# A change to a kernel

A Trainium2 kernel in raw Bass. Each change is traced through the code before it is run; then its result is given, and at the end why.

## The inputs

From the reference program:

~~~python
D_MODEL = 1024
BATCH = 1
SEQ = 512
DEPTH = 1
CHUNK = 64
D_RNN = 1024
RNN_BLOCKS = 16
RNN_BLOCK_DIM = D_RNN // RNN_BLOCKS
CONV_WIDTH = 4
LRU_C = 8.0
N_HEADS = 16
N_KV_HEADS = 4
HEAD_DIM = 64
D_ATTN = N_HEADS * HEAD_DIM
D_KV = N_KV_HEADS * HEAD_DIM
IDX_HEADS = 8
IDX_DIM = 64
TOPK_MAX = 256
D_FF = 4 * D_MODEL
N_BRANCHES = 2
EPS = 1e-6
SPLITS = (D_RNN, D_RNN, D_ATTN, D_KV, D_KV, IDX_HEADS * IDX_DIM, IDX_DIM, IDX_HEADS, N_BRANCHES * D_MODEL)
D_IN = D_RNN + D_RNN + D_ATTN + D_KV + D_KV + IDX_HEADS * IDX_DIM + IDX_DIM + IDX_HEADS + N_BRANCHES * D_MODEL
MEM_LEN = 256
GLA_HEADS = 4
GLA_DK = 64
GLA_DV = 128
GLA_RANK = 16
GLA_TAU = 16.0
GLA_CHUNK = 64
SWA_HEADS = 8
SWA_KV_HEADS = 2
SWA_DH = 64
WINDOW = 128
REL_BUCKETS = 32
REL_MAX_DIST = 128
CROSS_HEADS = 4
CROSS_DH = D_MODEL // CROSS_HEADS
D_FF_2 = 2816
CONV_WIDTH_2 = 3
GLA_KW = GLA_HEADS * GLA_DK
GLA_VW = GLA_HEADS * GLA_DV
SWA_QW = SWA_HEADS * SWA_DH
SWA_KVW = SWA_KV_HEADS * SWA_DH
def setup_inputs(seed=0):
    out = dict(first_inputs(seed))
    for name, value in second_inputs(seed + 1).items():
        if name != "x":
            out[name + "_2"] = value
    return out
def setup_inputs(seed=0):
    import zlib
    import numpy as np
    out = dict(_drawn_inputs(seed))
    spreads = {}
    factors = {'norm1_w': 3.591,
     'rg_ba': 8.0,
     'rg_bx': 8.0,
     'q_norm_w': 8.0,
     'k_norm_w': 8.0,
     'idx_k_norm_w': 6.307,
     'gate_b': 8.0,
     'norm2_w': 2.814,
     'norm_mix_2': 4.761,
     'b_alpha_2': 3.636,
     'gla_gain_2': 8.0,
     'sinks_2': 45.048,
     'norm_cross_2': 8.0,
     'norm_mem_2': 8.0,
     'norm_ffn_2': 15.76,
     'conv_b_2': 32.405,
     'norm_final_2': 8.076}
    for name, (base, spread) in spreads.items():
        noise = np.random.default_rng([zlib.crc32(name.encode()), seed]).standard_normal(out[name].shape)
        drawn = base * np.exp(spread * noise) if base else spread * noise
        out[name] = __import__('jax').numpy.asarray(drawn.astype(out[name].dtype))
    for name, factor in factors.items():
        out[name] = (out[name] * factor).astype(out[name].dtype)
    return out
~~~

## The kernel

This version passes the check below. Parts that the changes do not touch are left out, as marked.

~~~python
from contextlib import ExitStack
import numpy as np
import concourse.bass as bass
from concourse import mybir
F32 = mybir.dt.float32
F32R = mybir.dt.float32r
BF16 = mybir.dt.bfloat16
I32 = mybir.dt.int32
ALU = mybir.AluOpType
ACT = mybir.ActivationFunctionType
AX = mybir.AxisListType.X
ds = bass.ds
P = 128
T = 512
# ... lines 15 to 17 left out
MEM = 256
# ... lines 19 to 35 left out
J_MEM = 172
J_OC = 188
# ... lines 38 to 73 left out
def build(nc, w_all, x_t, mem_t, vecs, consts, sel_c, rg_w, consts2, row_table, out):
    with ExitStack() as ctx:
        def sb(name, shape, dt=F32):
            return ctx.enter_context(nc.sbuf_tensor(name, shape, dt))
        def sem(name):
            return ctx.enter_context(nc.semaphore(name))
# ... lines 80 to 82 left out
        a_hi = sb("a_hi", [P, KT, T], F32R)
        a_lo = sb("a_lo", [P, KT, T], F32R)
# ... lines 85 to 88 left out
        ident = cst[:, 0:P]
# ... lines 90 to 103 left out
        arena = sb("arena", [P, 38, T])
        x = arena[:, 30:38, :]
        def tiles(i, n=1):
            return arena[:, i:i + n, :]
# ... lines 108 to 122 left out
        gate = arena[:, 19, :]
# ... lines 124 to 128 left out
        rg = [arena[:, 0, :], arena[:, 1, :]]
        rc = [arena[:, 2, :], arena[:, 3, :]]
        rr = [arena[:, 4, :], arena[:, 5, :]]
        ri = [arena[:, 6, :], arena[:, 7, :]]
        ra = [arena[:, 36, :], arena[:, 37, :]]
        rt = [arena[:, 8, :], arena[:, 19, :]]
# ... lines 135 to 141 left out
        g_qd = tiles(19, 4)
        g_ki = tiles(23, 2)
        g_ke = tiles(25, 2).rearrange("p a b -> p (a b)").rearrange("p (t c) -> p t c", c=256)
        g_bc = tiles(27, 2)
        g_e = arena[:, 29, :]
        g_vt = [arena[:, i, :].rearrange("p (t c) -> p t c", c=P) for i in (27, 28, 29, 0)]
        g_st = flat(tiles(4, 4)).rearrange("p (a n c) -> p a n c", a=2, c=P)
        g_at = [arena[:, i, :] for i in (1, 2, 3, 12)]
        g_o = tiles(23, 4)
        s_kz = tiles(2, 2)
        s_vz = tiles(17, 2).rearrange("p g (t c) -> p g t c", c=P)
        s_bias = flat(tiles(4, 4)).rearrange("p (h c) -> p h c", c=256)
        s_toep = flat(tiles(19, 4)).rearrange("p (h c) -> p h c", c=256)
        s_p = [flat(tiles(i, 2)).rearrange("p (n c) -> p n c", c=256) for i in (19, 21)]
        s_pt = [flat(tiles(i, 2)).rearrange("p (n c) -> p n c", c=P) for i in (27, 0)]
        s_y = tiles(13, 4)
        row_sb = arena[:, 29, :]
        c_q = tiles(0, 8)
# ... lines 160 to 166 stand in the diff
        f_u = [flat(tiles(i, 2))[:, 0:PAD + T] for i in (0, 2)]
        f_c = [arena[:, 4, :], arena[:, 5, :]]
        f_s = arena[:, 6, :]
        f_h = arena[:, 7, :]
        o_out = tiles(8, 8)
        job_ps = [ctx.enter_context(nc.psum_tensor(f"job{i}", [P, T], F32)) for i in range(2)]
        s_ps = [ctx.enter_context(nc.psum_tensor(f"score{i}", [P, T], F32)) for i in range(3)]
        t_ps = [ctx.enter_context(nc.psum_tensor(f"turn{i}", [P, T], F32)) for i in range(2)]
        o_ps = ctx.enter_context(nc.psum_tensor("o", [P, T], F32))
        rnn_ps = ((s_ps[0], s_ps[1]), (s_ps[2], o_ps))
        sums = o_ps[:, 0:P].rearrange("p (t c) -> p t c", c=32)
        raw_landed = [sem(f"raw_landed{i}") for i in range(SLOTS)]
        x_landed = [sem(f"x_landed{i}") for i in range(4)]
        SEMS = {}
        def s(name):
            if name not in SEMS:
                SEMS[name] = sem(name)
            return SEMS[name]
# ... lines 185 to 192 left out
        def _(sp):
# ... lines 194 to 197 left out
            with sp.Fori(1, J_END // SLOTS) as i:
# ... lines 199 to 203 left out
        def _(pool):
            nc.gpsimd.memset(rbuf[:], 0.0).then_inc(s("zeroed"), 1)
            with pool.Fori(0, J_END // SLOTS) as i:
# ... lines 207 to 226 left out
        def _(pe):
            mm, tp = nc.tensor.matmul, nc.tensor.transpose
            def block_of(k, kts, hi, lo, n=T, last=7, pieces=False):
                sl, ps = k % SLOTS, job_ps[k % 2]
                for kt in kts:
# ... lines 232 to 234 left out
                    mm(ps[:, 0:n], w_hi[:, sl, c], hi[:, kt, 0:n], start=kt == 0, stop=False)
                    mm(ps[:, 0:n], w_hi[:, sl, c], lo[:, kt, 0:n], start=False, stop=False)
                    ins = mm(ps[:, 0:n], w_lo[:, sl, c], hi[:, kt, 0:n], start=False, stop=kt == last)
# ... lines 238 to 240 left out
            def open_job(k, m=0):
                if not early(k, m):
                    pe.wait_ge(s("lo_ready"), m * (4 * PIECES) + (k + 1) * PIECES)
                if not (isinstance(m, int) and k + 4 * m < 2):
                    pe.wait_ge(s("job_taken"), 4 * m + (k - 1))
            def job(k, hi, lo, m=0, n=T, last=7, tiles_ready=None):
                open_job(k, m)
                if tiles_ready is None:
                    block_of(k, range(last + 1), hi, lo, n, last, early(k, m)).then_inc(s("job_done"), 1)
                    return
                counts, base = tiles_ready
                for kt in range(last + 1):
                    pe.wait_ge(counts, base + kt + 1)
                    ins = block_of(k, [kt], hi, lo, n, last, early(k, m))
                ins.then_inc(s("job_done"), 1)
            def sum_stat(src, col, rhs):
                for t in range(QT):
                    ins = mm(sums[:, t, col:col + 2], src[:, t * P:t * P + P], rhs, start=True, stop=True)
                return ins
            def turn_stat(c):
                pe.wait_ge(s("st_inv"), c + 1)
                for t in range(QT):
                    ins = tp(s_ps[2][:, t * P:t * P + P], rbuf[:, t, :], ident)
                ins.then_inc(s("st_turn"), 1)
            def spread(t, ps):
                return mm(ps, sel[:, t, :], row[0:SEL_ROWS, :], start=True, stop=True)
# ... lines 267 to 269 left out
            def norm_spread(c, k=None, hi=None, lo=None, n=T):
# ... lines 271 to 277 left out
                spread(0, t_ps[0][:]).then_inc(s("norm_spread"), 1)
                if k is not None:
                    block_of(k, range(6, 8), hi, lo, n, 7, early(k, 0)).then_inc(s("job_done"), 1)
            job(J_IK, a_hi, a_lo, tiles_ready=(s("xlo_ready"), 0))
# ... lines 282 to 284 left out
            job(J_IQ + 1, a_hi, a_lo)
            pe.wait_ge(s("qk_sq"), 1)
            sum_stat(sq[:, 0], 0, halves).then_inc(s("st_sum"), 1)
            job(J_IQ + 2, a_hi, a_lo)
            turn_stat(1)
            for t in range(QT):
                ins = tp(t_ps[1][:, t * P:t * P + P], p1[:, 0, t * P:t * P + P], ident)
            ins.then_inc(s("iw_turned"), 1)
            pe.wait_ge(s("st_row"), 2)
            pe.wait_ge(s("rstd_ready"), 1)
            spread(0, t_ps[0][:]).then_inc(s("qk_spread"), 1)
            job(J_IQ + 3, a_hi, a_lo)
            job(J_K, a_hi, a_lo)
            job(J_K + 1, a_hi, a_lo)
            pe.wait_ge(s("ik_landed"), 16)
            pe.wait_ge(s("job_taken"), 5)
            for n in range(24):
# ... lines 302 to 304 left out
                mm(s_ps[n % 3][:, 0:P * (t + 1)], p1[:, J_IQ + h // 2, t * P:t * P + P],
                   ikz[:, h % 2, 0:P * (t + 1)], start=True, stop=True).then_inc(s("idx_mm"), 1)
            job(J_V, a_hi, a_lo)
            job(J_V + 1, a_hi, a_lo)
            pe.wait_ge(s("qk_sq"), 2)
            sum_stat(sq[:, 1], 0, halves).then_inc(s("qk_sum"), 1)
            with pe.Fori(0, 2) as i:
                for k in range(4):
                    job(J_Q + k, a_hi, a_lo, m=i)
                    pe.wait_ge(s("qk_sq"), 4 * i + (k + 3))
                    for t in range(QT):
                        ins = mm(o_ps[:, ds(i * 8 + (t * 32 + 2 * k + 2), 2)], sq[:, k % 2, t * P:t * P + P],
                                 halves, start=True, stop=True)
                    ins.then_inc(s("qk_sum"), 1)
            turn_v = [t_ps[0], t_ps[1]]
            pe.wait_ge(s("iw_ready"), 1)
            for c in range(2):
                for t in range(QT):
                    ins = tp(turn_v[c][:, t * P:t * P + P], p1[:, J_V + c, t * P:t * P + P], ident)
                ins.then_inc(s("v_turned"), 1)
            job(J_RNN, a_hi, a_lo)
            pe.wait_ge(s("qk_sq"), 11)
            sum_stat(sq[:, 0], 18, halves).then_inc(s("st_sum"), 1)
            job(J_RNN + 1, a_hi, a_lo)
# ... lines 329 to 331 left out
            for n in range(10):
                if n >= 4:
                    pe.wait_ge(s("qk_normed"), n - 3)
                spread(n, (t_ps + s_ps)[n % 4][:]).then_inc(s("qk_spread"), 1)
            def rnn_gates(u, i):
                pe.wait_ge(s("conv_done"), i * 2 + (u + 1))
                pe.wait_ge(s("rgw_landed"), (i + 1) * 16)
                for c in range(2):
                    ins = mm(rnn_ps[u][c][:], rgw[:, u, c * P:c * P + P], rc[u], start=True, stop=True)
                ins.then_inc(s("rnn_mm"), 1)
            def rnn_body(i, ahead):
                job(J_RNN + 2, a_hi, a_lo, m=i)
                job(J_RNN + 3, a_hi, a_lo, m=i)
                rnn_gates(0, i)
                if ahead:
                    job(J_RNN + 4, a_hi, a_lo, m=i)
                    rnn_gates(1, i)
                    job(J_RNN + 5, a_hi, a_lo, m=i)
            with pe.Fori(0, 3) as i:
# ... lines 351 to 353 left out
            def head(kvt, i, hh):
# ... lines 355 to 358 left out
                def scores(qt, ps):
                    w = P * (qt + 1)
                    mm(ps[:, 0:w], identb[:], keep[:, qt, 0:w], start=True, stop=False)
                    mm(ps[:, 0:w], q_now[:, u, qt * P:qt * P + P], kz[:, 2 * kvt + half, 0:w],
# ... lines 363 to 376 left out
                for kt in range(4):
                    ins = tp(t_ps[0][:, kt * P:kt * P + P], prob[:, 3, kt * P:kt * P + P], ident)
                ins.then_inc(s("att_turn"), 1)
                pe.wait_ge(s("att_prob"), m0 * 4 + (4 * n + 3))
                tp(t_ps[1][:, 0:P], prob[:, 0, 0:P], ident)
                for kt in range(2):
                    ins = tp(t_ps[1][:, P + kt * P:2 * P + kt * P], prob[:, 1, kt * P:kt * P + P], ident)
# ... lines 384 to 387 left out
                for kt in range(3):
                    ins = tp(t_ps[0][:, kt * P:kt * P + P], prob[:, 2, kt * P:kt * P + P], ident)
# ... lines 390 to 395 left out
                for kt in range(4):
                    ins = mm(o_ps[:, kt * P:T], vz[:, 2 * kvt + half, kt, :], prob_t[:, kt, kt * P:T],
# ... lines 398 to 403 left out
            for kvt in range(2):
                with pe.Fori(0, 2) as i:
                    for hh in range(4):
                        head(kvt, i, hh)
            def jobs8(k, hi, lo, m=0, tiles_ready=None, n=T, last=7):
                with pe.Fori(0, 2) as i:
                    for c in range(4):
                        job(k + c, hi, lo, m=i + m, n=n, last=last, tiles_ready=tiles_ready if c == 0 else None)
            jobs8(J_G1, a_hi, a_lo)
            jobs8(J_OA, b_hi, b_lo, tiles_ready=(s("ylo_ready"), 0))
            jobs8(J_OUT, a_hi, a_lo, tiles_ready=(s("mlo_ready"), 0))
            job(J_FF, b_hi, b_lo, tiles_ready=(s("xlo_ready"), 8))
            norm_stat(3, 1)
            norm_spread(3, J_FF + 1, b_hi, b_lo)
            for c in range(2, 8):
                job(J_FF + c, b_hi, b_lo)
            jobs8(J_FF + 8, a_hi, a_lo, tiles_ready=(s("flo_ready"), 0))
            with pe.Fori(1, 4) as g:
                with pe.Fori(0, 2) as i:
                    for c in range(4):
                        job(J_FF + c, b_hi, b_lo, m=g * 4 + i)
                with pe.Fori(0, 2) as i:
                    for c in range(4):
                        job(J_FF + 8 + c, a_hi, a_lo, m=g * 4 + i,
                            tiles_ready=(s("flo_ready"), g * 8) if c == 0 else None)
            def in2_jobs(first, n):
                for k in range(J_IN2 + first, J_IN2 + first + n):
                    job(k, b_hi, b_lo)
            job(J_IN2, b_hi, b_lo, tiles_ready=(s("xlo_ready"), 16))
# ... lines 433 to 436 left out
            pe.wait_ge(s("job_taken"), J_IN2 + 1)
            mm(s_ps[2][:, 0:384], rel_rows, bucket, start=True, stop=True).then_inc(s("rel_mm"), 1)
            for c in range(2):
                ins = mm(s_ps[c][:], w_alpha[:, c * P:c * P + P], in2[:, 12, :], start=True, stop=True)
            ins.then_inc(s("gla_z"), 1)
            in2_jobs(3, 7)
            pe.wait_ge(s("job_taken"), J_IN2 + 9)
            for h in range(4):
# ... lines 445 to 448 left out
                for t in range(QT):
                    ins = tp(t_ps[h % 2][:, t * P:t * P + P], in2[:, 4 + h, t * P:t * P + P], ident)
# ... lines 451 to 454 left out
            for c in range(2):
                for t in range(QT):
                    ins = tp(t_ps[c][:, t * P:t * P + P], in2[:, 2 + c, t * P:t * P + P], ident)
                ins.then_inc(s("gk_turned"), 1)
            def gla_products(h):
                for t in range(QT):
                    c = slice(t * P, t * P + P)
                    ins = mm((s_ps + s_ps)[h][:, c], g_ki[:, h // 2, c], g_qd[:, h, c], start=True, stop=True)
# ... lines 463 to 469 left out
            for n in range(7):
# ... lines 471 to 475 left out
                for h in range(4):
                    ins = mm(t_ps[n % 2][:, h * P:h * P + P], g_ke[r, n // 2, h // 2 * P:h // 2 * P + P],
# ... lines 478 to 481 left out
            for h in range(4):
# ... lines 483 to 488 left out
                for t in range(QT):
                    c = slice(t * P, t * P + P)
                    mm(ps[:, c], g_vt[h][:, t, :], g_at[h][:, c], start=t == 0, stop=False,
                       skip_group_check=True)
                for n in range(1, 8):
                    ins = mm(ps[:, 64 * n:64 * n + 64], g_st[:, h // 2, n, :], g_qd[:, h, 64 * n:64 * n + 64],
# ... lines 495 to 503 left out
            pe.wait_ge(s("job_taken"), J_OUT2)
            for t in range(QT):
                ins = tp(t_ps[0][:, t * P:t * P + P], in2[:, 18, t * P:t * P + P], ident)
            ins.then_inc(s("sv_turned"), 1)
            def bias_band(c):
                mm(t_ps[(c + 1) % 2][:], flip, s_toep[:, 2 * c:2 * c + 2, :], start=True, stop=True).then_inc(
                    s("bias_mm"), 1)
            def go_spread(h):
                spread(h, job_ps[h % 2][:]).then_inc(s("go_spread"), 1)
# ... lines 513 to 521 left out
            def swa_scores(n):
# ... lines 523 to 525 left out
                for b in range(QT):
                    k0 = max(b - 1, 0) * P
                    c0 = b % 2 * 256 + (P if b == 0 else 0)
                    ins = mm(banks[n % 2][b // 2][:, c0:b % 2 * 256 + 256], in2[:, 13 + t, b * P:b * P + P],
# ... lines 530 to 540 left out
            for n in range(8):
# ... lines 542 to 545 left out
                for c in range(2):
                    for b in (2 * c, 2 * c + 1):
                        for e in range(2):
                            if b == 0 and e == 0:
                                continue
                            ins = tp(t_ps[c][:, (b % 2 * 2 + e) * P:(b % 2 * 2 + e + 1) * P],
                                     s_p[n % 2][:, b, e * P:e * P + P], ident)
# ... lines 553 to 559 left out
                    pe.wait_ge(s("swa_out"), t - 1)
                for b in range(QT):
                    for e in range(2):
                        if b == 0 and e == 0:
                            continue
                        ins = mm(job_ps[t % 2][:, b * P:b * P + P], s_vz[:, half, b - 1 + e, :],
                                 s_pt[n % 2][:, 2 * b + e, :], start=half == 0 and b == 0,
                                 stop=half == 1 and b == 3 and e == 1, skip_group_check=True)
                ins.then_inc(s("swa_pv"), 1)
            pe.wait_ge(s("swa_out"), 4)
            jobs8(J_OUT2, a_hi, a_lo, tiles_ready=(s("y2lo_ready"), 0))
            job(J_QC, b_hi, b_lo, tiles_ready=(s("xlo_ready"), 24))
            norm_stat(6, 3)
            norm_spread(6, J_QC + 1, b_hi, b_lo)
            for c in range(2, 8):
                job(J_QC + c, b_hi, b_lo)
            job(J_MEM, a_hi, a_lo, n=MEM, tiles_ready=(s("memlo_ready"), 0))
            pe.wait_ge(s("memacc_done"), 8)
            for e in range(2):
# ... lines 579 to 591 stand in the diff
                    for e in range(2):
                        ins = mm(banks[c % 2][q // 2][:, q % 2 * 256:q % 2 * 256 + 256],
# ... lines 594 to 630 stand in the diff
                    job(k, b_hi, b_lo, tiles_ready=(s("xlo_ready"), 32))
                    norm_stat(8, 4)
                    norm_spread(8, k + 1, b_hi, b_lo)
                    job(k + 2, b_hi, b_lo)
                    job(k + 3, b_hi, b_lo)
                with pe.Fori(1 if gi == 0 else 0, g // 2) as i:
                    for c in range(4):
                        job(k + c, b_hi, b_lo, m=i)
                k, done = k + 2 * g, done + g
                open_job(k)
                for kt in range(g - 2):
                    pe.wait_ge(s("hlo_ready"), done - g + kt + 1)
                    block_of(k, [kt], a_hi, a_lo, last=g - 1)
                open_job(k + 1)
                block_of(k + 1, range(g - 2), a_hi, a_lo, last=g - 1)
                for kt in (g - 2, g - 1):
                    pe.wait_ge(s("hlo_ready"), done - g + kt + 1)
                    ins = block_of(k, [kt], a_hi, a_lo, last=g - 1)
                ins.then_inc(s("job_done"), 1)
                block_of(k + 1, range(g - 2, g), a_hi, a_lo, last=g - 1).then_inc(s("job_done"), 1)
                for c in range(2, 8):
                    job(k + c, a_hi, a_lo, last=g - 1)
# ... lines 653 to 656 left out
        def _(act):
            fn = nc.scalar.activation
            def split(k, m=0):
                sl = k % SLOTS
                act.wait_ge(raw_landed[sl], 16 * m + 16 * (k // SLOTS + 1))
                if not (isinstance(m, int) and k + 4 * m < SLOTS):
                    act.wait_ge(s("job_done"), 4 * m + (k - 3))
                fn(w_hi[:, sl], raw[:, sl], ACT.Copy).then_inc(s("hi_ready"), 1)
# ... lines 665 to 667 left out
            def rows(c):
                act.wait_ge(s("st_turn"), c + 1)
                fn(row[:], s_ps[2][:], ACT.Copy).then_inc(s("st_row"), 1)
            def take_rstd(n, dst=None, w=T):
                act.wait_ge(s("norm_spread"), n)
                fn(rstd[:] if dst is None else dst, t_ps[0][:, 0:w], ACT.Copy).then_inc(s("rstd_ready"), 1)
# ... lines 674 to 677 left out
            def prep(n, f, name, hi):
                square_tile(n, f, x[:, f, :])
                fn(hi[:, f, :], x[:, f, :], ACT.Copy, scale=vcol(name, f)).then_inc(s("xhi_ready"), 1)
# ... lines 681 to 694 left out
            for f in range(8):
                act.wait_ge(x_landed[f // 2], 16)
                fn(a_hi[:, f, :], x[:, f, :], ACT.Copy, scale=vcol("norm1", f)).then_inc(s("xhi_ready"), 1)
# ... lines 698 to 708 left out
            act.wait_ge(s("job_taken"), 1)
# ... lines 710 to 715 left out
            fn(iw, t_ps[1][:].rearrange("p (t c) -> p t c", c=P)[:, :, 64:72], ACT.Copy,
# ... lines 717 to 722 left out
            for n in range(24):
# ... lines 724 to 728 left out
                if n == 12:
                    act.wait_ge(s("job_taken"), J_K + 1)
                    fn(sq[:, 1, :], p1[:, J_K, :], ACT.Square).then_inc(s("qk_sq"), 1)
            split(10)
            act.wait_ge(s("job_taken"), J_K + 2)
            fn(sq[:, 0, :], p1[:, J_K + 1, :], ACT.Square).then_inc(s("qk_sq"), 1)
            split(11)
            with act.Fori(0, 2) as i:
                for c in range(4):
                    split(J_Q + 3 + c, i)
                    act.wait_ge(s("job_taken"), i * 4 + (J_Q + c + 1))
# ... lines 740 to 742 left out
            for c in range(2):
                act.wait_ge(s("v_turned"), c + 1)
                v4 = t_ps[c][:].rearrange("p (t c) -> p t c", c=P)
                fn(vz[:, 2 * c, :, 0:64], v4[:, :, 0:64], ACT.Copy)
                fn(vz[:, 2 * c + 1, :, 64:128], v4[:, :, 64:128], ACT.Copy).then_inc(s("vz_ready"), 1)
# ... lines 748 to 751 left out
            def conv_head(u, i):
                act.wait_ge(s("job_taken"), i * 4 + (J_RNN + 2 * u + 1))
# ... lines 754 to 756 left out
            def gelu_square(u, i):
                act.wait_ge(s("job_taken"), i * 4 + (J_RNN + 2 * u + 2))
# ... lines 759 to 778 left out
            def rnn_pair(i, ahead):
# ... lines 780 to 799 left out
                for u in range(2):
                    act.wait_ge(s("rnn_y"), i * 2 + (u + 1))
                    fn(at(b_hi, i * 2 + u), rt[u], ACT.Copy).then_inc(s("rhi_ready"), 1)
            def q_copy(tile):
                for u in range(2):
                    fn(q_now[:, u, :], at(q_raw, tile + u), ACT.Copy).then_inc(s("q_copied"), 1)
            with act.Fori(0, 3) as i:
# ... lines 807 to 811 left out
            def two_pairs(kvt, i):
                for hh in range(4):
# ... lines 814 to 821 left out
                    for e, qt in enumerate((3, 2)):
# ... lines 823 to 825 left out
                        fn(prob_t[:, 0:qt + 1, qt * P:qt * P + P],
                           t_ps[0][:, 0:P * (qt + 1)].rearrange("p (k c) -> p k c", c=P),
                           ACT.Copy).then_inc(s("turn_act"), 1)
                    if half == 0:
                        act.wait_ge(s("job_taken"), i * 4 + (J_MIX + n + 1))
                        act.wait_ge(s("params_ready"), 1)
                        fn(gate, gate, ACT.Tanh, scale=0.5, bias=scol(48, f)).then_inc(s("gate_ready"), 1)
                    else:
                        act.wait_ge(s("att_pv"), i * 4 + (n + 2))
                        fn(at(arena, f + Y_ATT), o_ps[:], ACT.Copy).then_inc(s("att_out"), 1)
            with act.Fori(0, 2) as i:
# ... lines 837 to 844 left out
            with act.Fori(0, 2) as i:
                for c in range(4):
                    split(J_G1 + 3 + c, i)
                    fn(at(b_hi, i * 4 + c), at(y_att, i * 4 + c), ACT.Copy).then_inc(s("yhi_ready"), 1)
                    act.wait_ge(s("job_taken"), i * 4 + (J_G1 + c + 1))
                    fn(at(sg1, i * 4 + c), at(sg1, i * 4 + c), ACT.Tanh, scale=0.5,
                       bias=scol(56, i * 4 + c)).then_inc(s("sg_ready"), 1)
            with act.Fori(0, 2) as i:
                for c in range(4):
                    split(J_OA + 3 + c, i)
                    act.wait_ge(s("mix_ready"), i * 4 + (c + 1))
                    fn(at(a_hi, i * 4 + c), at(mix, i * 4 + c), ACT.Copy, scale=0.5).then_inc(s("mhi_ready"), 1)
            for f in range(8):
                split(J_OUT + 3 + f)
                act.wait_ge(s("job_taken"), J_OUT + f + 1)
                prep(1, f, "norm2", b_hi)
            def ff_hidden(c, g, i):
                n = g * 8 + i * 4 + (c + 1)
                act.wait_ge(s("job_taken"), g * 16 + i * 4 + (J_FF + c + 1))
# ... lines 864 to 874 left out
            with act.Fori(0, 2) as i:
                for c in range(4):
                    split(J_FF + 11 + c, i)
            with act.Fori(1, 3) as g:
                with act.Fori(0, 2) as i:
# ... lines 880 to 882 left out
                with act.Fori(0, 2) as i:
                    for c in range(4):
                        split(J_FF + 11 + c, g * 4 + i)
            with act.Fori(0, 2) as i:
# ... lines 887 to 890 left out
            for f in range(8):
                split(J_FF + 59 + f)
                act.wait_ge(s("job_taken"), J_FF + 57 + f)
# ... lines 894 to 902 left out
            fn(row_sb[:, 0:384], s_ps[2][:, 0:384], ACT.Copy).then_inc(s("rel_row"), 1)
# ... lines 904 to 932 left out
            for h in range(4):
# ... lines 934 to 936 left out
                fn(g_vt[h], t_ps[h % 2][:].rearrange("p (t c) -> p t c", c=P), ACT.Copy).then_inc(
                    s("gvt_ready"), 1)
            split(J_IN2 + 15)
            for c in range(2):
                act.wait_ge(s("gk_turned"), c + 1)
                fn(g_ke[:, :, c * P:c * P + P], t_ps[c][:].rearrange("p (t c) -> p t c", c=P),
                   ACT.Copy).then_inc(s("get_ready"), 1)
            for k in range(16, 20):
                split(J_IN2 + k)
                if k == 17:
                    act.wait_ge(s("job_taken"), J_IN2 + 13)
                    for h in range(4):
                        fn(in2[:, 8 + h, :], in2[:, 8 + h, :], ACT.Silu).then_inc(s("gr_silu"), 1)
            for h in range(4):
# ... lines 951 to 953 left out
                fn(g_o[:, h, :], (o_ps, s_ps[1])[h % 2][:], ACT.Copy).then_inc(s("go_ready"), 1)
# ... lines 955 to 964 left out
            def bias_copy(c):
                act.wait_ge(s("bias_mm"), c + 1)
                fn(s_bias[:, 2 * c:2 * c + 2, :], t_ps[(c + 1) % 2][:].rearrange("p (h c) -> p h c", c=256),
                   ACT.Copy).then_inc(s("bias_ready"), 1)
# ... lines 969 to 971 left out
            v4 = t_ps[0][:].rearrange("p (t c) -> p t c", c=P)
            fn(s_vz[:, 0, :, 0:64], v4[:, :, 0:64], ACT.Copy)
            fn(s_vz[:, 1, :, 64:128], v4[:, :, 64:128], ACT.Copy).then_inc(s("swa_values"), 1)
# ... lines 975 to 985 left out
            def swa_probabilities(n):
                half = n % 2
                act.wait_ge(s("swa_inv"), n + 1)
                for b in range(QT):
                    ins = fn(s_p[half][:, b, :], s_p[half][:, b, :], ACT.Copy, scale=w_inv[half][:, b:b + 1])
# ... lines 991 to 994 left out
            for n in range(8):
# ... lines 996 to 998 left out
                fn(s_pt[n % 2][:, 1:4, :], t_ps[0][:, P:T].rearrange("p (b c) -> p b c", c=P),
                   ACT.Copy).then_inc(s("swa_pt"), 1)
                act.wait_ge(s("swa_turn"), 2 * n + 2)
                fn(s_pt[n % 2][:, 4:8, :], t_ps[1][:].rearrange("p (b c) -> p b c", c=P),
                   ACT.Copy).then_inc(s("swa_pt"), 1)
# ... lines 1004 to 1007 left out
                if n % 2 == 1:
                    act.wait_ge(s("swa_pv"), n + 1)
                    fn(s_y[:, n // 2, :], job_ps[n // 2 % 2][:], ACT.Copy).then_inc(s("swa_out"), 1)
            act.wait_ge(s("swa_out"), 4)
            for f in range(8):
                fn(a_hi[:, f, :], g_o[:, f, :] if f < 4 else s_y[:, f - 4, :], ACT.Copy).then_inc(s("y2hi"), 1)
            for f in range(8):
                split(J_OUT2 + 3 + f)
                act.wait_ge(s("job_taken"), J_OUT2 + f + 1)
                prep(3, f, "cross", b_hi)
            act.wait_ge(s("y2lo_ready"), 8)
            act.dma_start(memx, mem_t.rearrange("k p t -> p k t")).then_inc(s("mem_landed"), 16)
            split(J_QC + 3)
            root(6)
            split(J_QC + 4)
            rows(6)
            take_rstd(4)
            act.wait_ge(s("mem_landed"), 16)
            act.wait_ge(s("acc_done"), 32)
            for f in range(8):
                if f < 6:
                    split(J_QC + 5 + f)
                if f >= 2:
                    act.wait_ge(s("memacc_done"), f - 1)
                fn(sq[:, f % 2, 0:MEM], memx[:, f, :], ACT.Square).then_inc(s("memsq"), 1)
                fn(a_hi[:, f, 0:MEM], memx[:, f, :], ACT.Copy, scale=vcol("mem", f)).then_inc(s("memhi"), 1)
            split(J_MEM + 3)
            root(7)
            split(J_MEM + 4)
            rows(7)
# ... lines 1038 to 1046 stand in the diff
                for q in range(QT):
                    fn(c_p[c % 2][:, q, :], bank2[c % 2][q // 2][:, q % 2 * 256:q % 2 * 256 + 256], ACT.Exp,
                       bias=w_max[c % 2][:, q:q + 1], scale=1 / 16,
                       accum_out=w_sum[c % 2][:, q:q + 1]).then_inc(s("cr_exp"), 1)
            def cross_probabilities(c):
                act.wait_ge(s("cr_inv"), c + 1)
# ... lines 1053 to 1076 stand in the diff
                prep(4, f, "ffn", b_hi)
            def ff2_pair(p, job0, i, f, m):
                for u in range(2):
                    act.wait_ge(s("job_taken"), i * 4 + (job0 + u + 1))
                    col = i * 2 + (22 * u + p)
                    fn(f_c[u], f_u[u][:, PAD:PAD + T], ACT.Identity, scale=vcol("conv_w2", col + 88),
                       bias=vcol("conv_b2", col)).then_inc(s("f_head"), 1)
                act.wait_ge(s("f_conv"), i * 4 + (2 * m + 1))
                fn(f_s, f_c[0], ACT.Silu).then_inc(s("f_silu"), 1)
                act.wait_ge(s("f_prod"), i * 2 + (m + 1))
                fn(at(a_hi, i * 2 + f), f_h, ACT.Copy).then_inc(s("hhi_ready"), 1)
            k, done = J_FF2, 0
            for gi, g in enumerate(FF2_GROUPS):
                if gi == 0:
                    split(k + 3)
                    root(8)
                    split(k + 4)
                    rows(8)
                    take_rstd(6)
# ... lines 1096 to 1099 left out
                with act.Fori(1 if gi == 0 else 0, g // 2) as i:
# ... lines 1101 to 1105 left out
                if gi < len(FF2_GROUPS) - 1:
                    with act.Fori(0, 2) as i:
                        for c in range(4):
                            split(k + 3 + c, i)
                else:
                    for f in range(8):
                        if k + 3 + f < J_END:
                            split(k + 3 + f)
                        act.wait_ge(s("job_taken"), k + f + 1)
# ... lines 1115 to 1124 left out
        def _(dve):
# ... lines 1126 to 1138 left out
            def take(k, dst, m=0, w=T, by=None):
                done(k, m)
                tt(dst, job_ps[k % 2][:, 0:w], rstd[:] if by is None else by, ALU.mult).then_inc(s("job_taken"), 1)
# ... lines 1142 to 1173 left out
            v.tensor_copy(identb[:], ident).then_inc(s("identb_ready"), 1)
# ... lines 1175 to 1189 left out
            dve.wait_ge(s("rstd_ready"), 1)
            take(J_IK, p1[:, 0, :])
            take(J_IQ, p1[:, 1, :])
            take(J_IQ + 1, p1[:, 2, :])
            inverse(1, [(rbuf[:, :, 0:2], sums[:, :, 0:2], 1.0 / 64, EPS)])
            take(J_IQ + 2, p1[:, 3, :])
            dve.wait_ge(s("qk_spread"), 1)
            dve.wait_ge(s("job_taken"), 1)
            settle()
            stt(ikz[0:64, 0, :], p1[0:64, 0, :], vcol("ikn")[0:64], t_ps[0][0:64, :]).then_inc(s("ik_normed"), 1)
            for k in (J_IQ + 3, J_K, J_K + 1):
                take(k, p1[:, k, :])
# ... lines 1202 to 1216 left out
            for k in (J_V, J_V + 1):
                take(k, p1[:, k, :])
            for c in range(8):
# ... lines 1220 to 1227 left out
                take(J_Q + c, p1[:, J_Q + c, :])
# ... lines 1229 to 1240 left out
            for n in range(10):
                dve.wait_ge(s("qk_spread"), n + 2)
                ps = (t_ps + s_ps)[n % 4]
# ... lines 1244 to 1258 left out
            def rnn_pair(i, ahead):
                dve.wait_ge(s("job_taken"), i * 4 + (J_RNN + 1))
                conv_tail(0, i)
                take(J_RNN + 2, rx[1][:, PAD:PAD + T], m=i)
                take(J_RNN + 3, rg[1], m=i)
                dve.wait_ge(s("job_taken"), i * 4 + (J_RNN + 4))
# ... lines 1265 to 1271 left out
                if ahead:
                    take(J_RNN + 4, rx[0][:, PAD:PAD + T], m=i)
# ... lines 1274 to 1283 left out
                if ahead:
                    take(J_RNN + 5, rg[0], m=i)
# ... lines 1286 to 1303 left out
            take(J_RNN, rx[0][:, PAD:PAD + T])
            take(J_RNN + 1, rg[0])
            with dve.Fori(0, 3) as i:
# ... lines 1307 to 1311 left out
            for kvt in range(2):
                with dve.Fori(0, 2) as i:
                    began = st.enter(i, 20)
                    for hh in range(4):
# ... lines 1316 to 1340 left out
                        did(v.tensor_copy(prob_t[:, 0, 0:P], t_ps[1][:, 0:P]))
                        v.tensor_copy(prob_t[:, 0:2, P:2 * P], t_ps[1][:, P:3 * P].rearrange(
                            "p (k c) -> p k c", c=P)).then_inc(s("turn_dve"), 1)
                        if half == 0:
                            take(J_MIX + n, gate, m=i)
                        else:
                            done(J_MIX + n, i)
                            dve.wait_ge(s("gate_ready"), i * 2 + (kvt * 4 + hh // 2 + 1))
                            stt(at(mix, f), gate, 1.0, job_ps[(J_MIX + n) % 2][:], ALU.add,
                                ALU.mult).then_inc(s("job_taken"), 1)
                    st.leave(began, 2, 20, 0)
            with dve.Fori(0, 2) as i:
                for c in range(4):
                    take(J_G1 + c, at(sg1, i * 4 + c), m=i)
# ... lines 1355 to 1357 left out
            with dve.Fori(0, 2) as i:
                began = st.enter(i, 0)
                for c in range(4):
# ... lines 1361 to 1364 left out
                    stt(at(sg1, f), at(sg1, f), 1.0, job_ps[(J_OA + c) % 2][:], ALU.add, ALU.mult).then_inc(
                        s("job_taken"), 1)
                    dve.wait_ge(s("job_taken"), i * 4 + (J_OA + c + 1))
# ... lines 1368 to 1372 left out
            def add_to_x(k, f):
                done(k)
                tt(x[:, f, :], x[:, f, :], job_ps[k % 2][:], ALU.add).then_inc(s("job_taken"), 1)
                dve.wait_ge(s("job_taken"), k + 1)
# ... lines 1377 to 1380 left out
            def ff_hidden(c, g, i):
# ... lines 1382 to 1386 left out
                stt(act_t[:, c % 2, :], job_ps[k % 2][:], 0.0, rstd[:], ALU.max, ALU.mult).then_inc(
                    s("job_taken"), 1)
# ... lines 1389 to 1391 left out
            def ff_down(c, g, i):
                done(J_FF + 8 + c, g * 4 + i)
                xf = at(x, i * 4 + c)
                tt(xf, xf, job_ps[(J_FF + c) % 2][:], ALU.add).then_inc(s("job_taken"), 1)
            norm_inverse(3)
            dve.wait_ge(s("rstd_ready"), 2)
            for c in range(8):
                ff_hidden(c % 4, 0, c // 4)
            with dve.Fori(0, 2) as i:
                for c in range(4):
                    ff_down(c, 0, i)
            with dve.Fori(1, 3) as g:
                with dve.Fori(0, 2) as i:
                    for c in range(4):
                        ff_hidden(c, g, i)
                with dve.Fori(0, 2) as i:
                    for c in range(4):
                        ff_down(c, g, i)
            with dve.Fori(0, 2) as i:
# ... lines 1411 to 1416 left out
            dve.wait_ge(s("rstd_ready"), 3)
            def take_in2(first, n=1):
                for k in range(first, first + n):
                    take(J_IN2 + k, in2[:, in2_tile[k], :])
# ... lines 1421 to 1477 left out
            for n in range(7):
# ... lines 1479 to 1484 left out
                for h in range(4):
                    r = slice(64 * (h % 2), 64 * (h % 2) + 64)
                    new, add = g_st[r, h // 2, n + 1, :], t_ps[n % 2][r, h * P:h * P + P]
# ... lines 1488 to 1504 left out
            def go_norm(h):
                dve.wait_ge(s("go_spread"), h + 1)
                did(stt(g_o[:, h, :], g_o[:, h, :], vcol("gla"), job_ps[h % 2][:]))
# ... lines 1508 to 1550 left out
                dve.wait_ge(s("y2hi"), f + 1)
                tt(a_lo[:, f, :], g_o[:, f, :] if f < 4 else s_y[:, f - 4, :], a_hi[:, f, :].bitcast(F32),
                   ALU.subtract).then_inc(s("y2lo_ready"), 1)
            for f in range(8):
                add_to_x(J_OUT2 + f, f)
                prep(3, f, "cross", b_hi, b_lo)
            norm_inverse(6)
            dve.wait_ge(s("rstd_ready"), 4)
            for f in range(8):
                take(J_QC + f, c_q[:, f, :])
                dve.wait_ge(s("memsq"), f + 1)
                if f == 0:
                    v.tensor_copy(acc[:, 0:MEM], sq[:, 0, 0:MEM]).then_inc(s("memacc_done"), 1)
                else:
                    dve.wait_ge(s("memacc_done"), f)
                    tt(acc[:, 0:MEM], acc[:, 0:MEM], sq[:, f % 2, 0:MEM], ALU.add).then_inc(s("memacc_done"), 1)
                dve.wait_ge(s("memhi"), f + 1)
                stt(a_lo[:, f, 0:MEM], memx[:, f, :], vcol("mem", f), a_hi[:, f, 0:MEM].bitcast(F32), ALU.mult,
# ... lines 1569 to 1578 stand in the diff
                    did(v.tensor_reduce(w_max[c % 2][:, 2 * b:2 * b + 2],
                                        banks[c % 2][b][:].rearrange("p (q c) -> p q c", c=MEM), AX, ALU.max))
                settle()
                ts(w_max[c % 2], w_max[c % 2], -1.0 / 16).then_inc(s("cr_max"), 1)
# ... lines 1583 to 1600 stand in the diff
            for u in range(2):
                did(v.memset(f_u[u][:, 0:PAD], 0.0))
            norm_inverse(8)
            dve.wait_ge(s("rstd_ready"), 6)
            def ff2_pair(p, job0, i, f, m):
                for u in range(2):
                    take(job0 + u, f_u[u][:, PAD:PAD + T], m=i)
                    dve.wait_ge(s("job_taken"), i * 4 + (job0 + u + 1))
                    for j in range(2):
                        dve.wait_ge(s("f_head"), i * 4 + (2 * m + u + 1)) if j == 0 else settle()
                        ins = stt(f_c[u], f_u[u][:, PAD - 2 + j:PAD - 2 + j + T],
                                  vcol("conv_w2", i * 2 + (44 * j + 22 * u + p)), f_c[u], ALU.mult, ALU.add)
                        if j == 0:
                            did(ins)
                    ins.then_inc(s("f_conv"), 1)
                dve.wait_ge(s("f_silu"), i * 2 + (m + 1))
                dve.wait_ge(s("f_conv"), i * 4 + (2 * m + 2))
                tt(f_h, f_s, f_c[1], ALU.mult).then_inc(s("f_prod"), 1)
# ... lines 1619 to 1623 left out
            for gi, g in enumerate(FF2_GROUPS):
# ... lines 1625 to 1627 left out
                first = 1 if gi == 0 else 0
                with dve.Fori(first, g // 2) as i:
                    began = st.enter(i - first if first else i, 4)
                    for pp in range(2):
                        ff2_pair(before + pp, k + 2 * pp, i, pp, before + pp)
                    st.leave(began, g // 2 - first, 4, 0)
                k, before = k + 2 * g, before + g
                if gi < len(FF2_GROUPS) - 1:
                    with dve.Fori(0, 2) as i:
                        for c in range(4):
                            done(k + c, i)
                            xf = at(x, i * 4 + c)
                            tt(xf, xf, job_ps[(k + c) % 2][:], ALU.add).then_inc(s("job_taken"), 1)
# ... lines 1641 to 1646 left out
            dve.wait_ge(s("rstd_ready"), 7)
# ... lines 1648 to 1658 left out
def layout(i):
# ... lines 1660 to 1709 left out
    first = (p < 64) + 0 * np.arange(64)
    consts = np.concatenate([(p == c), first * UNSEEN, first * MASKED, p < 64, p >= 64, np.ones((P, 2)),
# ... lines 1712 to 1729 left out
    return {
        "w_all": w_all, "x_t": i["x"][0].T.reshape(KT, P, T), "mem_t": i["mem_2"][0].T.reshape(KT, P, MEM),
# ... lines 1732 to 1746 left out
~~~

## The check

Each version is built for the chip and then run in the instruction-level simulator with its race detector on. The run must end, and the outputs must be finite and agree with the reference within bounds. A version can fail by a data race, a semaphore race, a deadlock, NaN or inf, wrong values, a read of memory that it has not written, or a refusal by the build. The simulator fills memory that was never written with NaN and refuses most reads of bytes that still belong to an earlier tile.

## Change 1, to the kernel above

~~~diff
--- before.py
+++ after.py
@@ -160,7 +160,7 @@
         c_k = flat(tiles(8, 4)).rearrange("p (k c) -> p k c", c=MEM)
         c_v = flat(tiles(12, 4)).rearrange("p (e c) -> p e c", c=D)
         c_p = [flat(tiles(i, 2)).rearrange("p (n c) -> p n c", c=MEM) for i in (22, 24)]
-        c_pt = [tiles(20, 2), tiles(26, 2)]
+        c_pt = [[arena[:, i, :] for i in pair] for pair in ((20, 21), (26, 27), (16, 17), (18, 29))]
         c_vt = flat(tiles(16, 4)).rearrange("p (k c) -> p k c", c=MEM)
         memx = flat(tiles(20, 4)).rearrange("p (k c) -> p k c", c=MEM)
         rstd_m = arena[:, 28, 0:MEM]
@@ -579,13 +579,8 @@
                 ins = mm(sums[:, e, 0:2], acc[:, e * P:e * P + P], ones2, start=True, stop=True)
             ins.then_inc(s("st_sum"), 1)
             norm_spread(7, J_MEM + 1, a_hi, a_lo, MEM)
-            job(J_MEM + 2, a_hi, a_lo, n=MEM)
-            job(J_MEM + 3, a_hi, a_lo, n=MEM)
-            with pe.Fori(0, 3) as i:
-                for c in range(4):
-                    job(J_MEM + 4 + c, a_hi, a_lo, m=i, n=MEM)
-            pe.wait_ge(s("job_taken"), J_OC)
             def cross_scores(c):
+                pe.wait_ge(s("job_taken"), J_MEM + 2 * c + 2)
                 if c >= 2:
                     pe.wait_ge(s("cr_exp"), 4 * (c - 1))
                 for q in range(QT):
@@ -594,37 +589,69 @@
                                  c_q[:, 2 * c + e, q * P:q * P + P], c_k[:, 2 * c + e, :],
                                  start=e == 0, stop=e == 1)
                 ins.then_inc(s("cr_mm"), 1)
-            cross_scores(0)
-            cross_scores(1)
-            for c in range(4):
+            def turn_values(c):
+                pe.wait_ge(s("job_taken"), J_MEM + 8 + 2 * c + 2)
+                pe.wait_ge(s("cr_pt"), 2 * min(c + 2, 4))
+                for kk in range(2):
+                    for e in range(2):
+                        ins = tp(t_ps[0][:, (e * 2 + kk) * P:(e * 2 + kk + 1) * P],
+                                 c_vt[:, 2 * c + kk, e * P:e * P + P], ident)
+                ins.then_inc(s("cv_turned"), 1)
+            def turn_probabilities(c):
+                pe.wait_ge(s("cr_prob"), c + 1)
+                pe.wait_ge(s("rstd_ready"), 5)
+                if c >= 1:
+                    pe.wait_ge(s("cr_pt"), 2 * c)
                 if c >= 2:
                     pe.wait_ge(s("cv_ready"), c - 1)
-                for kk in range(2):
-                    for e in range(2):
-                        ins = tp(t_ps[c % 2][:, (e * 2 + kk) * P:(e * 2 + kk + 1) * P],
-                                 c_vt[:, 2 * c + kk, e * P:e * P + P], ident)
-                ins.then_inc(s("cv_turned"), 1)
-            pe.wait_ge(s("cv_ready"), 4)
-            for c in range(4):
-                pe.wait_ge(s("cr_prob"), c + 1)
-                if c >= 1:
-                    pe.wait_ge(s("cr_pt"), 2 * c)
                 for e in range(2):
                     for q in range(QT):
                         ins = tp(t_ps[e][:, q * P:q * P + P], c_p[c % 2][:, q, e * P:e * P + P], ident)
                     ins.then_inc(s("cr_turn"), 1)
-                if c < 2:
-                    cross_scores(c + 2)
-                pe.wait_ge(s("cr_pt"), 2 * c + 2)
+            def cross_values(c):
+                pe.wait_ge(s("cv_ready"), c + 1)
                 for k in range(2):
                     if c >= 1:
                         pe.wait_ge(s("clo_ready"), 2 * c + k - 1)
+                    else:
+                        pe.wait_ge(s("job_taken"), J_OC - 1 + k)
                     for e in range(2):
-                        ins = mm(job_ps[k][:], c_v[:, e, (2 * c + k) * P:(2 * c + k + 1) * P], c_pt[c % 2][:, e, :],
+                        ins = mm(job_ps[k][:], c_v[:, e, (2 * c + k) * P:(2 * c + k + 1) * P], c_pt[c][e],
                                  start=e == 0, stop=e == 1)
                     ins.then_inc(s("cr_pv"), 1)
-            pe.wait_ge(s("clo_ready"), 8)
-            jobs8(J_OC, a_hi, a_lo)
+            for k in (2, 3):
+                job(J_MEM + k, a_hi, a_lo, n=MEM)
+            cross_scores(0)
+            for k in (4, 5):
+                job(J_MEM + k, a_hi, a_lo, n=MEM)
+            cross_scores(1)
+            for k in (6, 7, 8):
+                job(J_MEM + k, a_hi, a_lo, n=MEM)
+            turn_probabilities(0)
+            job(J_MEM + 9, a_hi, a_lo, n=MEM)
+            cross_scores(2)
+            job(J_MEM + 10, a_hi, a_lo, n=MEM)
+            turn_probabilities(1)
+            job(J_MEM + 11, a_hi, a_lo, n=MEM)
+            turn_values(0)
+            cross_scores(3)
+            job(J_MEM + 12, a_hi, a_lo, n=MEM)
+            turn_probabilities(2)
+            job(J_MEM + 13, a_hi, a_lo, n=MEM)
+            turn_values(1)
+            job(J_MEM + 14, a_hi, a_lo, n=MEM)
+            turn_probabilities(3)
+            job(J_MEM + 15, a_hi, a_lo, n=MEM)
+            turn_values(2)
+            cross_values(0)
+            pe.wait_ge(s("cv_ready"), 3)
+            turn_values(3)
+            for c in (1, 2, 3):
+                cross_values(c)
+            pe.wait_ge(s("clo_ready"), 7)
+            job(J_OC, a_hi, a_lo, tiles_ready=(s("clo_ready"), 0))
+            for c in range(1, 8):
+                job(J_OC + c, a_hi, a_lo)
             k, done = J_FF2, 0
             for gi, g in enumerate(FF2_GROUPS):
                 if gi == 0:
@@ -1038,9 +1065,6 @@
             take_rstd(5, rstd_m, MEM)
             split(J_MEM + 5)
             split(J_MEM + 6)
-            with act.Fori(0, 3) as i:
-                for c in range(4):
-                    split(J_MEM + 7 + c, i)
             bank2 = ((s_ps[0], s_ps[1]), (s_ps[2], o_ps))
             def cross_exp(c):
                 act.wait_ge(s("cr_max"), c + 1)
@@ -1053,24 +1077,51 @@
                 for q in range(QT):
                     ins = fn(c_p[c % 2][:, q, :], c_p[c % 2][:, q, :], ACT.Copy, scale=w_inv[c % 2][:, q:q + 1])
                 ins.then_inc(s("cr_prob"), 1)
-            cross_exp(0)
-            for c in range(4):
-                act.wait_ge(s("cv_turned"), c + 1)
-                fn(c_v[:, :, 2 * c * P:(2 * c + 2) * P], t_ps[c % 2][:].rearrange("p (e c) -> p e c", c=2 * P),
-                   ACT.Copy).then_inc(s("cv_ready"), 1)
-            cross_probabilities(0)
-            cross_exp(1)
-            for c in range(4):
+            def take_turned(c):
                 for e in range(2):
                     act.wait_ge(s("cr_turn"), 2 * c + e + 1)
-                    fn(c_pt[c % 2][:, e, :], t_ps[e][:], ACT.Copy).then_inc(s("cr_pt"), 1)
-                if c < 3:
-                    cross_probabilities(c + 1)
-                if c < 2:
-                    cross_exp(c + 2)
+                    if c == 2 and e == 0:
+                        act.wait_ge(s("cv_turned"), 2)
+                    fn(c_pt[c][e], t_ps[e][:], ACT.Copy).then_inc(s("cr_pt"), 1)
+            def take_values(c):
+                act.wait_ge(s("cv_turned"), c + 1)
+                fn(c_v[:, :, 2 * c * P:(2 * c + 2) * P], t_ps[0][:].rearrange("p (e c) -> p e c", c=2 * P),
+                   ACT.Copy).then_inc(s("cv_ready"), 1)
+            def high_values(c):
                 for k in range(2):
                     act.wait_ge(s("cr_pv"), 2 * c + k + 1)
                     fn(a_hi[:, 2 * c + k, :], job_ps[k][:], ACT.Copy).then_inc(s("chi_ready"), 1)
+            split(J_MEM + 7)
+            split(J_MEM + 8)
+            cross_exp(0)
+            split(J_MEM + 9)
+            cross_probabilities(0)
+            split(J_MEM + 10)
+            split(J_MEM + 11)
+            cross_exp(1)
+            split(J_MEM + 12)
+            take_turned(0)
+            cross_probabilities(1)
+            split(J_MEM + 13)
+            cross_exp(2)
+            split(J_MEM + 14)
+            take_turned(1)
+            cross_probabilities(2)
+            take_values(0)
+            split(J_MEM + 15)
+            cross_exp(3)
+            split(J_MEM + 16)
+            take_turned(2)
+            cross_probabilities(3)
+            split(J_MEM + 17)
+            take_values(1)
+            split(J_MEM + 18)
+            take_turned(3)
+            take_values(2)
+            high_values(0)
+            take_values(3)
+            for c in (1, 2, 3):
+                high_values(c)
             for f in range(8):
                 split(J_OC + 3 + f)
                 act.wait_ge(s("job_taken"), J_OC + f + 1)
@@ -1569,10 +1620,6 @@
                     ALU.subtract).then_inc(s("memlo_ready"), 1)
             inverse(7, [(rbuf[:, 0:2, 0:2], sums[:, 0:2, 0:2], 1.0 / D, EPS)])
             dve.wait_ge(s("rstd_ready"), 5)
-            for f in range(8):
-                take(J_MEM + f, c_k[:, f, :], w=MEM, by=rstd_m)
-            for f in range(8):
-                take(J_MEM + 8 + f, c_vt[:, f, :], w=MEM, by=rstd_m)
             def cross_max(c):
                 dve.wait_ge(s("cr_mm"), c + 1)
                 for b in range(2):
@@ -1583,18 +1630,34 @@
             def cross_inverse(c):
                 dve.wait_ge(s("cr_exp"), 4 * c + 4)
                 v.reciprocal(w_inv[c % 2], w_sum[c % 2]).then_inc(s("cr_inv"), 1)
-            cross_max(0)
-            cross_inverse(0)
-            cross_max(1)
-            for c in range(4):
-                if c < 3:
-                    cross_inverse(c + 1)
-                if c < 2:
-                    cross_max(c + 2)
+            def take_keys(first, n):
+                for f in range(first, first + n):
+                    take(J_MEM + f, c_k[:, f, :], w=MEM, by=rstd_m)
+            def take_values(first, n):
+                for f in range(first, first + n):
+                    take(J_MEM + 8 + f, c_vt[:, f, :], w=MEM, by=rstd_m)
+            def low_values(c):
                 for k in range(2):
                     dve.wait_ge(s("chi_ready"), 2 * c + k + 1)
                     tt(a_lo[:, 2 * c + k, :], job_ps[k][:], a_hi[:, 2 * c + k, :].bitcast(F32),
                        ALU.subtract).then_inc(s("clo_ready"), 1)
+            take_keys(0, 5)
+            cross_max(0)
+            take_keys(5, 2)
+            cross_inverse(0)
+            cross_max(1)
+            take_keys(7, 1)
+            take_values(0, 2)
+            cross_inverse(1)
+            cross_max(2)
+            take_values(2, 2)
+            cross_inverse(2)
+            cross_max(3)
+            take_values(4, 2)
+            cross_inverse(3)
+            take_values(6, 2)
+            for c in range(4):
+                low_values(c)
             for f in range(8):
                 add_to_x(J_OC + f, f)
                 prep(4, f, "ffn", b_hi, b_lo)
~~~

### Trace

1. The diff, hunk by hunk.
   - `c_pt` goes from two pairs to four: arena tiles (20,21), (26,27), (16,17), (18,29).
   - PE: the looped `J_MEM+4..15` jobs and the `J_OC` wait go. `cross_scores` gains a `job_taken` wait. `turn_values`, `turn_probabilities` and `cross_values` are interleaved with the jobs, on `t_ps` and `job_ps`, and `cv_turned`, `cr_turn`, `cr_pt`, `cv_ready`.
   - PE: `jobs8(J_OC)` becomes eight straight jobs.
   - ACT: the looped splits are unrolled. `take_turned` and `take_values` are interleaved with them, and `high_values` comes after the last of them.
   - DVE: the `J_MEM` takes are interleaved with `cross_max` and `cross_inverse`. `low_values` comes last.

2. Space and overlap of the new `c_pt`. `c_vt` is tiles 16 to 19 seen as 8 rows of 256, so rows 0,1 are in tile 16, rows 2,3 in 17, rows 4,5 in 18 and rows 6,7 in 19. `c_p` holds 22 to 25, `c_v` holds 12 to 15, `c_k` 8 to 11, `c_q` 0 to 7, and `rstd_m` is in 28. Tiles 20 and 21 were `memx`, whose DVE reads precede `take_keys`, and `cross_exp(0)` waits `cr_max` behind them. So pair 0 is free, but pairs 2 and 3 land on `c_vt`.

3. Early scores. `cross_scores(c)` waits `job_taken >= J_MEM + 2c + 2`, which covers keys 2c and 2c+1, exactly the `c_k` rows read. `cross_scores(1)` writes `s_ps[2]` and `o_ps`, last used by the statistics of norm 7. DVE waited for `rstd_ready` 5 before the first take, and that follows `rows(7)` and `inverse(7)`. Closed by `dve.wait_ge(s("rstd_ready"), 5)`.

4. Schedule, first part, numbering memory jobs 0 to 15. PE runs 2, 3, scores 0, then 4, 5, scores 1, then 6, 7, 8.
   - Job k needs `job_taken` at job k-1's index, meaning job k-2 taken. DVE takes 0 to 4, runs `cross_max(0)`, then takes 5 and 6, so jobs up to 8 open.
   - ACT `split(k)` needs job k-4 done. Split 7 needs job 3 and split 8 needs job 4, both available.
   - `cross_exp(0)` gets `cr_max` 1, and DVE `cross_inverse(0)` gets `cr_exp` 4. `cross_probabilities(0)` then gives `cr_prob` 1.
   - Splits 9, 10 and 11 need jobs 5, 6 and 7. `cross_exp(1)` needs `cross_max(1)`, which has `cr_mm` 2. Split 12 needs job 8.
   No cycle so far.

5. Middle part.
   - PE `turn_probabilities(0)` brings `cr_turn` to 2, then job 9 (taken through key 7), scores 2 (`cr_exp` 4), and job 10.
   - ACT `take_turned(0)` brings `cr_pt` to 2. `cross_probabilities(1)` needs `cr_inv` 2, which follows `take_values(0, 2)` and so jobs 8 and 9, both done.
   - PE `turn_probabilities(1)` has `cr_prob` 2 and `cr_pt` 2, so `cr_turn` becomes 4. Job 11 follows.
   - ACT split 13, `cross_exp(2)` (scores 2 done), split 14 (job 10 done), and `take_turned(1)` bring `cr_pt` to 4.
   - PE `turn_values(0)` waits `cr_pt >= 2 * min(2, 4) = 4`, met. `cv_turned` becomes 1.
   - ACT `cross_probabilities(2)` needs `cr_inv` 3, behind values 2 and 3 (jobs 10 and 11), met. `take_values(0)` brings `cv_ready` to 1.

6. Next section. PE: `cross_scores(3)` needs `cr_exp` 8, met. Job 12 follows. `turn_probabilities(2)` needs `cr_prob` 3, `cr_pt` 4 and `cv_ready` 1, all met, so `cr_turn` reaches 6. Job 13 needs split 13 and job 11 taken, both met. Then PE reaches `turn_values(1)`. Its first wait is for `J_MEM + 8 + 2*1 + 2`, values 2 and 3, met. Its second is `pe.wait_ge(s("cr_pt"), 2 * min(c + 2, 4))`, which for c=1 is 6.

7. Who can raise `cr_pt` from 4 to 6? The only increment is in `take_turned`, two per call. Calls 0 and 1 gave 4, so calls up to 2 must finish. ACT passes split 15 (job 11 done), `cross_exp(3)` (scores 3 done, `cross_max(3)` after `cross_inverse(2)`) and split 16 (job 12 done), then enters `take_turned(2)`. `cr_turn >= 5` is met. Then:
   `if c == 2 and e == 0: act.wait_ge(s("cv_turned"), 2)`.
   `cv_turned` rises once per `turn_values`, on its last transpose. After `turn_values(0)` it is 1, and the second increment belongs to `turn_values(1)`.

8. Could another path supply either count? No other printed line increments `cv_turned` or `cr_pt`; the old blocks that did are removed. The regions left out near here lie in earlier or later parts, and the changed cross section is printed in full. PE stands in `turn_values(1)` waiting for `cr_pt` 6, with 4 present. ACT stands in `take_turned(2)` before its first copy, waiting for `cv_turned` 2, with 1 present. Each engine runs its waits in program order, so neither reaches the other's increment. The cycle follows from program order and does not depend on timing.

9. The reason for the ACT wait is sound: `c_pt[2]` is tiles 16 and 17, holding `c_vt` rows 0 to 3 that `turn_values(1)` must read first. The PE wait protects `t_ps[0]`, still being read by the copies of `turn_probabilities(2)`. Both orders are demanded at once by this placement of `turn_values(1)` after `turn_probabilities(2)`.

10. Remaining places. `turn_values(2)` waits `cr_pt` 8, so after `take_turned(3)` has written `c_pt[3][0]`, tile 18. That tile holds `c_vt` rows 4 and 5, the very rows `turn_values(2)` transposes. Head 2's values would be head 3's probabilities: finite and wrong, with the accesses ordered. This comes after `turn_values(1)` and is never reached. `cross_values(0)` waits `J_OC - 1 + k`, 187 and 188, which frees banks 0 and 1 of `job_ps` correctly. The `c_p`, `w_inv` and `w_sum` reuse closes, since `cross_exp(2)` stands after `take_turned(0)` and `cross_probabilities(0)` on ACT.

11. Weighing. Two faults exist. The overwrite of tile 18 gives wrong values, but lies beyond the wait cycle. The cycle between `cr_pt >= 6` on PE and `cv_turned >= 2` on ACT is met first and on every schedule. DVE then starves too: it takes job 13, finishes `cross_inverse(3)` and waits for job 14. No race found in the section before that point. The forecast is a deadlock.

Verdict before the run: it deadlocks (chance of passing: 2 in 100).

### Result

The version deadlocked.

~~~text
DeadlockException: Deadlock detected!
simulate(): machine quiescent with 34 timeline(s) still parked — deadlock:
  core 0 I-10835: parked on SemWait { wait: SyncWait { sync_type: semaphore, id: 112, ant_name: Some("job_done"), wait_mode: sem_ge_imm, wait_value: Some(187), wait_reg: None }, receive_overhead_ns: 7 }
  core 0 I-11605: parked on SemWait { wait: SyncWait { sync_type: semaphore, id: 108, ant_name: Some("lo_ready"), wait_mode: sem_ge_reg, wait_value: None, wait_reg: Some("SP_tmp_76") }, receive_overhead_ns: 0 }
  core 0 I-126: parked on SemWait { wait: SyncWait { sync_type: semaphore, id: 110, ant_name: Some("hi_ready"), wait_mode: sem_ge_reg, wait_value: None, wait_reg: Some("Pool_tmp_123") }, receive_overhead_ns: 35 }
[cut]
~~~

## Trying a fix

Steps 7 and 8 found the cycle. `job_done` 187 is memory job 14, index 186, which PE never reaches behind `turn_values(1)`; the waiter is likely DVE. The other 31 timelines are cut. Moving `c_pt[2:]` onto spent `c_q` tiles also cures step 10's overwrite.

~~~diff
--- before.py
+++ after.py
@@ -161,5 +161,5 @@
         c_v = flat(tiles(12, 4)).rearrange("p (e c) -> p e c", c=D)
         c_p = [flat(tiles(i, 2)).rearrange("p (n c) -> p n c", c=MEM) for i in (22, 24)]
-        c_pt = [[arena[:, i, :] for i in pair] for pair in ((20, 21), (26, 27), (16, 17), (18, 29))]
+        c_pt = [[arena[:, i, :] for i in pair] for pair in ((20, 21), (26, 27), (0, 1), (2, 3))]
         c_vt = flat(tiles(16, 4)).rearrange("p (k c) -> p k c", c=MEM)
         memx = flat(tiles(20, 4)).rearrange("p (k c) -> p k c", c=MEM)
@@ -1081,6 +1081,4 @@
                 for e in range(2):
                     act.wait_ge(s("cr_turn"), 2 * c + e + 1)
-                    if c == 2 and e == 0:
-                        act.wait_ge(s("cv_turned"), 2)
                     fn(c_pt[c][e], t_ps[e][:], ACT.Copy).then_inc(s("cr_pt"), 1)
             def take_values(c):
~~~

Tiles 0 to 3 hold the queries of heads 0 and 1. Their last reads end before `cr_mm` 2, which ACT has seen through `cr_max` in `cross_exp(1)`. `take_turned(2)` then needs only `cr_turn`, so `cr_pt` reaches 6, and `c_vt` stays whole for every `turn_values`. `f_u` reuses tiles 0 to 3 only after DVE has followed all eight `cr_pv`. The risk is an unprinted use of these tiles or another hidden race; both look small. Chance of passing: 88 in 100.

The patched version passed the check.

The run confirms that the patched version ends with right values; it was not run on a chip. Both hunks passed together, so neither is proven alone. The patch breaks the cycle by removing the `cv_turned` wait in `take_turned`, and taking the late pairs of `c_pt` off `c_vt` storage makes that removal safe. The interleaving stays. It gives up only the change's choice of tiles for those pairs and the wait that guarded it. That DVE is the waiter remains a guess, since its `done` helper is left out. The printed messages show neither of the two waits of the cycle; these come from the code.

## Why change 1 failed

The deciding rule comes from the code: each engine meets its waits in program order, so two waits whose increments lie behind each other are never satisfied. Before the change each pair of `c_pt` lay off `c_vt`, and all four `cv_ready` increments came before the first probability turn, so no turn of values had to wait for `cr_pt`, and no copy into `c_pt` needed a new wait for `cv_turned`. The Trainium skill's page "Debugging Trainium Hangs" lists unsatisfiable semaphore waits as a cause, so a chip would hang too (not run).

The trace in hindsight. Steps 6 to 8 decided it, and their counts hold. Step 11's side forecast that DVE "waits for job 14" fits the printed 187, if `done` waits for one more than the job's index: 172 + 14 + 1 = 187.

Step 10's overwrite of tile 18 also recounts. The failing version never reached it, and the patched version lacks it because the last pair of `c_pt` moved from tiles 18 and 29 to tiles 2 and 3. Step 9 is wrong in one detail: `turn_values(1)` reads only `c_vt` rows 2 and 3, in tile 17, while rows 0 and 1 belong to `turn_values(0)`. The cycle does not depend on this.

The deadlock fits step 8's reading that no other increment rescued the pair.

To carry over. When a change interleaves two engines' blocks and adds a wait to protect a reused buffer, list both engines' waits and increments in program order at that point, and check that the two waits do not each need an increment that lies behind the other. Also check that the reused tile's last reader comes before the new write, not after it.
